# A change to a kernel

A Trainium2 kernel in raw Bass. Each change is traced through the code before it is run; then its result is given, and at the end why.

## The inputs

From the reference program:

~~~python
D_MODEL = 1024
BATCH = 1
SEQ = 256
DEPTH = 1
MIX_WIDTH = D_MODEL
HEAD_DIM = 64
SWA_Q_HEADS = 8
SWA_KV_HEADS = 2
SWA_GROUP = SWA_Q_HEADS // SWA_KV_HEADS
WINDOW = 128
BLOCK = 128
DIFF_HEADS = 4
DIFF_VDIM = 2 * HEAD_DIM
Q_BLOCK = 128
SWA_Q_COLS = SWA_Q_HEADS * HEAD_DIM
SWA_KV_COLS = SWA_KV_HEADS * HEAD_DIM
DIFF_QK_COLS = DIFF_HEADS * 2 * HEAD_DIM
DIFF_V_COLS = DIFF_HEADS * DIFF_VDIM
IN_COLS = SWA_Q_COLS + 2 * SWA_KV_COLS + 2 * DIFF_QK_COLS + DIFF_V_COLS
SWA_OUT = SWA_Q_HEADS * HEAD_DIM
DIFF_OUT = DIFF_HEADS * DIFF_VDIM
MEM_LEN = 256
CROSS_HEADS = 4
CROSS_HEAD_DIM = D_MODEL // CROSS_HEADS
D_FF = 4 * D_MODEL
ROPE_THETA = 10000.0
NORM_EPS = 1e-5
DEPTH_2 = 2
D_FF_2 = 2816
N_EVEN = (DEPTH_2 + 1) // 2
N_ODD = DEPTH_2 // 2
N_ADA = 9
EPS = 1e-6
NEG_INF = -1e30
CONV_WIDTH = 512
CONV_GROUPS = 8
CONV_TAPS = 3
MLA_HEADS = 8
MLA_NOPE = 64
MLA_ROPE = 32
MLA_V = 64
Q_LORA = 256
KV_LORA = 128
HY_IN = 3 * CONV_WIDTH + Q_LORA + KV_LORA + MLA_ROPE
def setup_inputs(seed=0):
    out = dict(first_inputs(seed))
    for name, value in second_inputs(seed + 1).items():
        if name != "x":
            out[name + "_2"] = value
    return out
def setup_inputs(seed=0):
    import zlib
    import numpy as np
    out = dict(_drawn_inputs(seed))
    spreads = {}
    factors = {'g_mix': 3.006,
     'sinks': 7.919,
     'lambda_q1': 3.711,
     'lambda_k2': 8.0,
     'g_diff': 4.324,
     'g_cross': 8.0,
     'g_mem': 8.0,
     'g_mlp': 3.185,
     'g_final': 2.747,
     'norm_g_2': 5.022,
     'final_g_2': 8.43,
     'hy_q_norm_2': 60.353,
     'hy_kv_norm_2': 64.0,
     'nsa_cmp_pe_2': 57.976,
     'nsa_gate_b_2': 64.0,
     'nsa_cmp_w1_2': 3.115}
    for name, (base, spread) in spreads.items():
        noise = np.random.default_rng([zlib.crc32(name.encode()), seed]).standard_normal(out[name].shape)
        drawn = base * np.exp(spread * noise) if base else spread * noise
        out[name] = __import__('jax').numpy.asarray(drawn.astype(out[name].dtype))
    for name, factor in factors.items():
        out[name] = (out[name] * factor).astype(out[name].dtype)
    return out
~~~

## The kernel

This version passes the check below. Parts that the changes do not touch are left out, as marked.

~~~python
import itertools
import math
from contextlib import ExitStack
import numpy as np
import concourse.bass as bass
from concourse import mybir
F32 = mybir.dt.float32
F32R = mybir.dt.float32r
I32 = mybir.dt.int32
ALU = mybir.AluOpType
ACT = mybir.ActivationFunctionType
AX = mybir.AxisListType
P = 128
S = 256
NT = S // P
D = 1024
KC = D // P
# ... lines 18 to 38 left out
NC = (S - 32) // 16 + 1
# ... lines 40 to 42 left out
class Turns:
    def __init__(self):
        self.who = []
    def add(self, who):
# ... lines 47 to 56 left out
class Plan:
# ... lines 58 to 85 left out
        self.ada_open = []
        self.ada_t = None
        self.ada_done = {}
        self.ada_closed = 0
# ... lines 90 to 100 left out
        self.slots.append(dict(n=WIDE if self.wide else RING, zc=self.zc_left))
# ... lines 102 to 106 left out
        last, zc = [None] * WIDE, None
# ... lines 108 to 143 left out
        for c0, w_, to in blocks:
# ... lines 145 to 180 left out
        last = self.groups[-1]["g"]
        return dict(w=wv, gate=gate, k0=k0, banks=[2 * ((last + 1 + nb) % 2) for nb in range(2)],
                    taken=[last - 1 + nb for nb in range(2)])
# ... lines 184 to 205 left out
        return dict(acc0=acc0, low=low, host=host, banks=[[o["banks"][nb] + tt for nb in range(2)] for tt in range(NT)], gate=o["gate"])
# ... lines 207 to 252 left out
        return dict(kind="edge_post", edge=st, splits=self.tick(b - 2, b + 1))
# ... lines 254 to 261 left out
        st.update(squares=dict(self.n_squares), rstd=[self.n_rstd - 1, self.n_rstd])
# ... lines 263 to 269 left out
    def norm_turn(self, st, col0=0, width=None, **to):
        st = dict(st, col0=col0, width=width or st["width"], lo0=self.norm_rounds, hi0=self.n_hi, **to)
# ... lines 272 to 281 left out
    def gate(self, layer, m):
        self.n_gates += 1
        self.ada_needed(layer, m)
        last = max(self.ada_done[layer, 2 * m + i] for i in range(2))
        self.stage("gate", last=last, t=self.T.add("A"), need=self.x_ready, n=self.n_gates, layer=layer, m=m)
# ... lines 287 to 300 left out
    def ada_needed(self, layer, part):
        assert self.ada_closed >= layer * ADA_N + 2 * (part + 1)
    def ada_until(self, units):
        self.ada_room = units
    def ada_unit(self):
        out = []
        for m in list(self.ada_open):
            m["age"] += 1
            out += self.ada_step(m)
        latest = self.ada_open[-1] if self.ada_open else None
        if self.ada_todo and self.ada_room >= 6 and (latest is None or latest["age"] >= self.ada_every[self.ada_n % 2]):
            out += self.ada_start()
        self.ada_room -= 1
        return out
    def ada_step(self, m):
# ... lines 316 to 333 stand in the diff
            m = self.ada_open[0]
            m["age"] += 1
            out += self.ada_step(m)
        return out
    def ada_start(self):
        layer, b = self.ada_todo.pop(0)
        m = dict(layer=layer, b=b, n=self.ada_n, age=0, scores=len(self.groups), norms=self.norm_seen)
        self.ada_n += 1
        self.ada_open.append(m)
        return [("ada_in", dict(m, h=0))]
    def mlp(self, kind, w_up, w_down, n, hb, gate, name):
# ... lines 345 to 357 left out
        def up(i, fills, tts, **kw):
# ... lines 359 to 361 left out
            return ("up", dict(dict(k0=k0, nk=ups[i], u=us[i], fills=fills, tts=tts, cs=range(ups[i]),
# ... lines 363 to 368 left out
        def hid_turn(tt, fills, base):
            t = self.T.add("AD")
            return t, ("hidT", dict(tt=tt, t=t, fill=fills[tt], base=base))
        double = kind == "swiglu"
        for j in range(n):
            e, us = [], {}
            fills = [self.U.add("D"), self.U.add("D")]
            base = 2 * (j % 2) if double else 0
# ... lines 377 to 418 left out
        return dict(acc0=acc0, low=low, host=host, banks=[[2 * tt + nb for nb in range(2)] for tt in range(NT)],
                    gate=gate and (self.n_gates, gate[2]))
    def mlp_tail(self, j, down_unit, downs, t_last, fills, last_base, base, hid_turn):
        e, low, host = [], dict(splits=None, skip=0), {}
        def down(u, i, t, base, tts, free, final=False, nbs=(0, 1), **kw):
            e.append(("down", dict(dict(k0=sum(downs[:i]), base=base, nk=downs[i], u=u, t=t, tts=tts, free=free,
                                        splits=[], final=final, nbs=nbs), **kw)))
        if len(downs) == 1:
            before, now = [down_unit(k, 0, downs[0]) for k in (j, j + 1)]
# ... lines 428 to 485 left out
    def attend(which, turned, w, gate, nest, k0=0, late=None):
# ... lines 487 to 530 left out
    for layer in range(2):
# ... lines 532 to 657 left out
def attention_turns(p, spec, nest):
    inner = {}
    for i in range(len(spec) + 3):
        if 1 <= i <= len(spec):
            g = spec[i - 1]
            n = (len(g["turn"]) + 3) // 4
            g["rounds"] = [p.T.add("A") for k in range(n)]
# ... lines 665 to 667 left out
        if 2 <= i < len(spec) + 2:
            spec[i - 2]["fill"] = p.U.add("D")
# ... lines 670 to 672 left out
def build(nc, A, out):
    p = make_plan(A)
    ctx = ExitStack()
    with ctx:
        def sb(name, shape, dt=F32):
            return ctx.enter_context(nc.sbuf_tensor(name, [P] + shape, dt))
        def sem(name):
            return ctx.enter_context(nc.semaphore(name))
# ... lines 681 to 686 left out
        aT = sb("aT", [KC, S], F32R)
        aTl = sb("aTl", [KC, S], F32R)
# ... lines 689 to 691 left out
        qT = sb("qT", [8, S])
        kz = sb("kz", [12, S])
        sp = sb("sp", [2, 1024])
        pT = sb("pT", [2, 8, P])
        tmp = sb("tmp", [2, 512])
        gbc = sb("gbc", [D])
        prow = sb("prow", [4, P])
# ... lines 699 to 705 stand in the diff
        causal_r = sb("causal_r", [P], F32R)
        band_r = sb("band_r", [S], F32R)
        cmask = sb("cmask", [NT, NC])
        cneg = sb("cneg", [NT, NC])
        prm = sb("prm", [N_PRM])
        prm2 = sb("prm2", [176])
        mod = sb("mod", [2, 72])
        msc = sb("msc", [3, 8])
        cact = sb("cact", [KC])
# ... lines 715 to 736 left out
        dsk = sb("dsk", [3, 2, 4])
        sums = sb("sums", [3, 8])
        rinv = sb("rinv", [3, 8])
        rg = sb("rg", [3, 8])
# ... lines 741 to 746 stand in the diff
        wide = sb("wide", [2, UNIT], F32R)
        vcb = kz[:, 10:12, :]
        gain = kz[:, 0:4, :].rearrange("p a b -> p (a b)")
        R, Rl = [[t[:, 2 * kv:2 * kv + 2, :].rearrange("p a (b c) -> p (a b) c", c=32) for kv in range(2)]
# ... lines 751 to 756 left out
        def tbank(n):
            return ps[:, 6 + n % 2, :]
        def sbank(g):
            return ps[:, 2 * (g % 2):2 * (g % 2) + 2, :].rearrange("p a b -> p (a b)")
        w_raw = [sem(f"w_raw{i}") for i in range(RING)]
# ... lines 762 to 768 stand in the diff
        mem_loaded, small_loaded = sem("mem_loaded"), sem("small_loaded")
        prm_loaded, gain_loaded = sem("prm_loaded"), sem("gain_loaded")
        consts_set = sem("consts_set")
        cact_ready, trig_ready, ang_ready = sem("cact_ready"), sem("trig_ready"), sem("ang_ready")
        lam_sums, lam_exps = sem("lam_sums"), sem("lam_exps")
        ss_act, ss_dve, rstd_ready = sem("ss_act"), sem("ss_dve"), sem("rstd_ready")
        root_ready, back_ready = sem("root_ready"), sem("back_root_ready")
        xn_act, xn_dve, xt_ready = sem("xn_act"), sem("xn_dve"), sem("turned_scaled")
        xg_ready, out_act, out_dve = sem("xg_ready"), sem("out_act"), sem("out_dve")
        nhi_ready, nlo_ready = sem("norm_hi_ready"), sem("norm_lo_ready")
        x_ready = sem("x_ready")
        z_roped, v_done, g_done = sem("z_roped"), sem("vector_steps"), sem("pool_steps")
        s_ready, s_taken, m_ready = sem("scores_ready"), sem("scores_taken"), sem("max_ready")
        p_ready, p_mixed, o_stored = sem("probs_ready"), sem("probs_mixed"), sem("o_stored")
        r_ready = sem("act_part_ready")
        dn_ss, dn_r, dn_done = sem("diff_ss"), sem("diff_rstd"), sem("diff_normed")
        gate_kept, gbc_loaded = sem("gate_kept"), sem("gbc_loaded")
        conv_y, conv_hi = sem("conv_y"), sem("conv_hi")
        conv_done, packed, kz_zero = sem("conv_done"), sem("packed"), sem("kz_zero")
        cmp_gathered, masks_set, gdiff_ready = sem("cmp_gathered"), sem("masks_set"), sem("gdiff_ready")
        cmp_r, cmp_rhi, cmp_rlo = sem("cmp_rows"), sem("cmp_rows_hi"), sem("cmp_rows_lo")
        gl_ready, gates_ready, stored = sem("gate_logits"), sem("gates_ready"), sem("stored")
        T, U = p.T, p.U
        first_stage = p.stages[0]
        def wait_used(eng, u, j):
            kind = p.used[u(j if isinstance(j, int) else 2)][0]
            eng.wait_ge({"w": w_used, "u": u_ready, "t": t_ready, "acc": acc_done}[kind], at(j, lambda j: p.used[u(j)][1]))
        def wait_emptied(eng, turns, n, j=0):
            n_ = n(j if isinstance(j, int) else 2)
            for who, s in (("A", t_act if turns is T else u_act), ("D", t_dve if turns is T else u_dve)):
# ... lines 799 to 806 left out
        def half(t, tt, h):
# ... lines 808 to 810 left out
        def square_dst(key, st, tt, h):
            return z[:, tt, D + 512 * h:D + 512 * h + 512] if key == "g" else half(xn, tt, h)
# ... lines 813 to 817 left out
        def edge_args(st, c):
# ... lines 819 to 822 left out
            layer, part_ = st["shift"]
# ... lines 824 to 913 left out
        def o_columns(st, r):
            c0 = st["chunk0"]
            if st.get("tiles"):
                return (slice(None), slice(c0, c0 + 4), slice(r * P, (r + 1) * P)), P
            return (slice(None), slice(c0 + 2 * r, c0 + 2 * r + 2), slice(None)), S
# ... lines 919 to 929 left out
        def wait_hi(act, u):
            act.wait_ge(w_raw[u % RING], arrived[u])
            if p.slots[u]["last"] is not None:
                wait_used(act, lambda j: p.slots[u]["last"], 0)
            if p.slots[u]["zc"]:
                fill, conv = p.slots[u]["zc"]
                act.wait_ge(u_ready, fill + 1)
# ... lines 937 to 942 left out
        def split_hi_half(act, units, i, first=None):
            for u in units:
                n = words(u) // 2
                c = slice(n * i, n * i + n)
# ... lines 947 to 951 left out
                elif first is not None:
                    ins.then_inc(first, 1)
        def split_lo(dve, units):
            for u in units:
                dve.wait_ge(w_hi, u + 1)
# ... lines 957 to 963 stand in the diff
            for tt in range(NT):
                sy.dma_start(x[:, tt], A["x"][0, tt * P:(tt + 1) * P, :]).then_inc(x_loaded[tt], 16)
            for u, (src, a, b, _) in enumerate(p.units):
                slot = u % RING
# ... lines 968 to 979 left out
            for tt in range(NT):
                for h in range(2):
# ... lines 982 to 985 left out
                    sy.dma_start(out[0, tt * P:(tt + 1) * P, 512 * h:512 * h + 512], half(xn, tt, h)).then_inc(stored, 16)
            sy.wait_ge(stored, 16 * 2 * NT)
        @block.tensor
        def _(pe):
# ... lines 990 to 993 left out
            def turn(t, items, rows=P):
                wait_free(pe, T, lambda j: t)
                for k, (src, col, kp) in enumerate(items):
                    m = src.shape[-1]
                    last = pe.transpose(tbank(t)[0:m, col:col + kp], src, ident[0:kp, 0:kp])
                last.then_inc(t_ready, 1)
# ... lines 1000 to 1004 left out
            def params(st):
                pe.wait_ge(consts_set, 2)
                warm(20)
                pe.wait_ge(prm_loaded, 16 * N_PRM_DMA)
                pe.wait_ge(consts_set, N_CONST)
# ... lines 1010 to 1012 left out
            def norm_turn(st):
# ... lines 1014 to 1026 left out
                for r, t in enumerate(st["rounds"]):
# ... lines 1028 to 1030 left out
                    some(r, 1).then_inc(t_ready, 1)
# ... lines 1032 to 1058 left out
            def linear(st):
# ... lines 1060 to 1062 left out
                for b, (n0, w, parts, fills, to, post) in enumerate(st["blocks"]):
# ... lines 1064 to 1066 left out
                    for i, tt in order:
                        part = parts[i]
                        u, k0, per, end = part["u"], part["k0"], part["per"], part["end"]
                        cols = slice(part["off"], part["off"] + w)
# ... lines 1071 to 1076 left out
                        if to == "conv":
                            for c in range(2):
                                cols = slice((2 * tt + c) * P, (2 * tt + c + 1) * P)
# ... lines 1080 to 1102 left out
                        for what, m in part["ev"]:
                            if what == "ada_out":
                                ada_out(m)
                            elif what == "stage":
                                handle(m)
            def handle(st):
                if st["kind"] in table:
# ... lines 1110 to 1122 stand in the diff
                    for what, e, get in events(st, j):
                        if what == "hidT":
                            tt = e["tt"]
                            wait_emptied(pe, U, lambda j: e["fill"])
                            turn(e["t"], [(hid(tt)[:, c * P:(c + 1) * P], c * P, P) for c in range(hb // P)])
                        elif what == "hidP":
                            wait_emptied(pe, U, lambda j: e["fill"])
                            turn(e["t"], [(hid(tt)[:, (2 * e["pair"] + c) * P:(2 * e["pair"] + c + 1) * P], c * S + tt * P, P)
                                          for c in range(2) for tt in range(NT)])
                        elif what == "up":
                            use(lambda j: e["u"])
                            wv, wl = [t.rearrange("p (a b) -> p a b", b=512) for t in (hi_of(e["u"]), lo_of(e["u"]))]
                            for tt in e["tts"]:
                                if e["k0"] == 0:
                                    wait_free(pe, U, lambda j: e["fills"][tt])
                                for c in e["cs"]:
                                    kc = e["k0"] + c
                                    end = kc == KC - 1
                                    if j == 0:
                                        wait_left(st, kc, tt)
                                    last = three(ubank(e["fills"][tt]), aT[:, kc, tt * P:(tt + 1) * P],
                                                 aTl[:, kc, tt * P:(tt + 1) * P], wv[:, c], wl[:, c],
                                                 kc == 0, kc == KC - 1)
# ... lines 1146 to 1149 left out
                        elif what == "down":
# ... lines 1151 to 1157 left out
                            for c, tt, nb in order:
                                kc = e["base"] + e["k0"] + c
# ... lines 1160 to 1333 left out
            def cmp_hid(st):
                for kv, (u, t) in enumerate(zip(st["units"], st["rounds"])):
# ... lines 1336 to 1342 left out
                    last.then_inc(t_ready, 1)
# ... lines 1344 to 1347 left out
            def cmp_out(st):
                kv = st["kv"]
                for t in st["rounds"]:
# ... lines 1351 to 1358 left out
                    last.then_inc(t_ready, 1)
            def gate(st):
                pe.wait_ge(t_dve, T.emptied("D", st["last"]))
# ... lines 1362 to 1368 left out
        def _(act):
# ... lines 1370 to 1398 left out
            def edge_scale(st, tt):
# ... lines 1400 to 1402 left out
                act.activation(half(xn, tt, 1), src, ACT.Copy, scale=rstd[:, n, tt:tt + 1]).then_inc(xn_act, 1)
# ... lines 1404 to 1412 left out
            def edge_columns(st, tt):
# ... lines 1414 to 1416 left out
                def first_chunk():
                    act.wait_ge(t_ready, t1 + 1)
# ... lines 1419 to 1434 left out
            def edge(st):
# ... lines 1436 to 1448 left out
                if st["acc"] is None:
# ... lines 1450 to 1452 left out
                    act.wait_ge(t_dve, 1)
                    act.activation(cact[:, :], prm[:, C_COL:C_COL + KC], ACT.Silu).then_inc(cact_ready, 1)
# ... lines 1455 to 1473 left out
            def norm_stats(st):
                n, src, dst = st["n"], src_of(st), norm_dst(st)
                wait_src(act, st, 0)
                if st["turn"] > 2:
                    act.wait_ge(t_ready, st["turn"])
# ... lines 1479 to 1498 left out
            def ada_loaded_by(m):
                if any(w["n"] == m["n"] and w["h"] == m["q0"] // 4 for w in waiting):
                    ada_ask()
            def ada_load(m):
                if m["scores"]:
                    act.wait_ge(s_ready, m["scores"])
                    act.wait_ge(nlo_ready, m["norms"])
# ... lines 1506 to 1512 stand in the diff
            def linear(st):
                for n0, w, parts, fills, to, post in st["blocks"]:
                    if post:
                        handle(post)
                    for part in parts:
# ... lines 1518 to 1535 left out
                        for what, m in part["ev"]:
                            if what == "ada_in":
                                ada_ask(m)
                            elif what == "ada_q" and m["q0"] % 4 == 0:
# ... lines 1540 to 1547 left out
            def mlp(st):
                nk = st["hb"] // P
                def body(j):
                    for what, e, get in events(st, j):
# ... lines 1552 to 1554 left out
                        if what == "hidT":
                            act.wait_ge(t_ready, e["t"] + 1)
# ... lines 1557 to 1559 left out
                        elif what == "hidP":
                            act.wait_ge(t_ready, e["t"] + 1)
                            act.activation(hT[:, 2 * e["pair"]:2 * e["pair"] + 2, :].rearrange("p a b -> p (a b)"),
                                           tbank(e["t"]), ACT.Copy).then_inc(t_act, 1)
# ... lines 1564 to 1582 left out
            def turns_of(st):
                for t, dst in zip(st["rounds"], transposes(st)[1]):
                    if "A" in T.who[t]:
                        act.wait_ge(t_ready, t + 1)
# ... lines 1587 to 1589 left out
            def o_T(st):
                if st["ready"] == "diff":
                    act.wait_ge(gdiff_ready, 1)
                for r, t in enumerate(st["rounds"]):
                    to, b = o_columns(st, r)
                    act.wait_ge(t_ready, t + 1)
# ... lines 1596 to 1614 left out
            def probs_out(g):
                for r, t in enumerate(g["rounds"]):
                    m = len(g["turn"][4 * r:4 * r + 4])
                    act.wait_ge(t_ready, t + 1)
                    act.activation(pT[:, g["g"] % 2, 4 * r:4 * r + m, :].rearrange("p a b -> p (a b)"),
                                   tbank(t)[:, 0:m * P], ACT.Copy).then_inc(t_act, 1)
            def attend(st):
                gs = st["groups"]
                act.wait_ge(t_ready, st["turned"][-1] + 1)
# ... lines 1624 to 1627 left out
                for i in range(len(gs) + 3):
                    if st["ahead"] <= i < len(gs):
                        exps(gs[i])
                    if 1 <= i <= len(gs):
                        g = gs[i - 1]
                        if i >= 3:
                            act.wait_ge(u_ready, gs[i - 3]["fill"] + 1)
# ... lines 1635 to 1658 left out
            def cmp_hid(st):
                for kv, t in enumerate(st["rounds"]):
                    split_hi(act, st["splits"][kv])
                    act.wait_ge(t_ready, t + 1)
                    act.activation(hid_rows[0:32, kv, :], tbank(t)[0:32, 0:P], ACT.Silu).then_inc(t_act, 1)
            def cmp_turn(st):
                for kv, t in enumerate(st["rounds"]):
                    act.wait_ge(t_ready, t + 1)
                    act.activation(hidc[:, kv, :], tbank(t)[:, 0:32], ACT.Copy).then_inc(t_act, 1)
                act.activation(dsk[:, 0, 1, 0:1], dsk[:, 0, 0, 0:1], ACT.Exp)
            def gate(st):
                act.wait_ge(t_ready, st["t"] + 1)
                if st["n"] > 1:
                    act.wait_ge(gate_kept, 16 * (st["n"] - 1))
                act.activation(grow[0:8, :], tbank(st["t"])[0:8, 0:P], ACT.Copy).then_inc(t_act, 1)
# ... lines 1674 to 1681 left out
        def _(dve):
# ... lines 1683 to 1690 left out
            def params(st):
                r0, r1 = st["rounds"]
                dve.wait_ge(t_ready, r0 + 1)
                dve.tensor_copy(prm[:, :], tbank(r0)[:, 0:N_PRM]).then_inc(t_dve, 1)
                dve.wait_ge(t_ready, r1 + 1)
                dve.tensor_copy(prm2[:, :], tbank(r1)[:, 0:176]).then_inc(t_dve, 1)
# ... lines 1697 to 1704 left out
            def edge_sum(st, tt, nb):
                acc, xs = st["acc"], half(x, tt, nb)
                if acc["gate"]:
                    dve.wait_ge(v_done, gated[tt, nb])
                    dve.tensor_tensor(xs, half(xn, tt, nb), xs, ALU.add).then_inc(x_ready, 1)
                    return
                dve.wait_ge(acc_done, acc["acc0"] + 2 * tt + nb + 1)
                dve.tensor_tensor(xs, ACC[:, acc["banks"][tt][nb], :], xs, ALU.add).then_inc(x_ready, 1)
                if st["rescale"] and tt == 0:
                    edge_gain_first(st, tt, nb)
            def edge_gain_first(st, tt, nb):
                dve.wait_ge(gain_loaded, 16)
                dve.wait_ge(x_ready, st["added"][tt][nb])
                dve.tensor_tensor(gained(tt, nb), half(x, tt, nb), gbc[:, 512 * nb:512 * nb + 512], ALU.mult).then_inc(x_ready, 1)
# ... lines 1719 to 1721 left out
            def edge_rescale(st, tt):
                n = st["g"]["n"]
                dve.wait_ge(back_ready, tt + 1)
                for h in range(2):
                    dve.tensor_scalar(half(x, tt, h), gained(tt, h), rstd[:, n, tt:tt + 1], None, ALU.mult).then_inc(x_ready, 1)
            def edge_scale(st, tt):
# ... lines 1728 to 1730 left out
                dve.tensor_scalar(half(xn, tt, 0), src, rstd[:, n, tt:tt + 1], None, ALU.mult).then_inc(xn_dve, 1)
# ... lines 1732 to 1736 left out
            def edge_q0(st, tt):
                t = st["turns"][tt][0]
                dve.wait_ge(t_ready, t + 1)
# ... lines 1740 to 1747 left out
                ins.then_inc(t_dve, 1)
                for k in range(2):
                    edge_low(st, k, 2 * k, 2, tt)
            def edge_last(st):
# ... lines 1752 to 1758 left out
                dve.tensor_scalar(half(xn, 1, 0), half(z, 1, 0), rstd[:, st["x"]["n"], 1:2], None, ALU.mult).then_inc(out_dve, 1)
            def edge_gain(st, tt, h):
                dve.wait_ge(gain_loaded, 32)
                dve.wait_ge(x_ready, st["added"][tt][h])
                dve.tensor_tensor(half(z, tt, h), half(x, tt, h), gain[:, 512 * h:512 * h + 512], ALU.mult).then_inc(xg_ready, 1)
            def edge(st):
# ... lines 1765 to 1767 left out
                if st["mod"]:
                    layer, k = st["mod"]
                    dve.wait_ge(t_dve, T.emptied("D", st["mod_last"]))
# ... lines 1771 to 1786 left out
                half = st["low"].get("half")
# ... lines 1788 to 1808 left out
            def split_lo_part(u, i, half=None):
                n = words(u) // 2
                c = slice(n * i, n * i + n)
                if half and i == 0:
                    dve.wait_ge(w_half, half)
                else:
                    dve.wait_ge(w_hi, u + 1)
                ins = dve.tensor_tensor(lo_of(u)[:, c], raw_of(u)[:, c], hi_of(u)[:, c].bitcast(F32), ALU.subtract)
# ... lines 1817 to 1830 left out
            def tables():
                dve.wait_ge(small_loaded, 16 * N_SMALL)
                for i in range(2):
                    link(dve.tensor_tensor(lam2[:, i, :], lamb[:, 2 * i, :], lamb[:, 2 * i + 1, :], ALU.mult))
                    dve.tensor_reduce(lam[:, 2 + i:3 + i], lam2[:, i, :], AX.X, ALU.add).then_inc(lam_sums, 1)
# ... lines 1836 to 1840 left out
            def norm_stats(st):
                n, src, dst = st["n"], src_of(st), norm_dst(st)
                wait_src(dve, st, 1)
                if st["turn"] > 2:
                    dve.wait_ge(t_ready, st["turn"])
# ... lines 1846 to 1851 left out
            def norm_split(st):
# ... lines 1853 to 1865 left out
                for r, t in enumerate(st["rounds"]):
                    m = min(2, w // P - 2 * r)
                    dve.wait_ge(t_ready, t + 1)
                    if st["lo0"] + r >= 2:
                        dve.wait_ge(nlo_ready, st["lo0"] + r - 1)
                    for c in range(m):
                        k = 2 * r + c
                        k += st["col0"]
                        ins = dve.tensor_scalar(tmp[:, (st["lo0"] + r) % 2, c * S:(c + 1) * S],
                                                tbank(t)[:, c * S:(c + 1) * S], prm[:, i + k:i + k + 1], None, ALU.mult)
                        if c < m - 1:
                            continue
                        ins.then_inc(t_dve, 1)
# ... lines 1879 to 1882 left out
            def rope(x1, x2, cos, sin, shape, last):
# ... lines 1884 to 1888 left out
                return [lambda: step(dve.tensor_tensor(t1, x1, cos, ALU.mult)),
# ... lines 1890 to 1893 left out
                        lambda: last(dve.tensor_tensor(x2, t1, t3, ALU.add))]
# ... lines 1895 to 1908 left out
            def ada_terms(m):
                n = m["n"]
                if n == 0 and m["q0"] == 0:
                    dve.wait_ge(cact_ready, 1)
                for q in range(m["q0"], m["q0"] + 2):
                    w, c = araw[q // 4][:, q % 4, :], cact[:, q:q + 1]
                    if q % 4 == 0:
                        dve.wait_ge(ada_loaded[q // 4], 16 * (n + 1))
                    if q == 0:
# ... lines 1918 to 1933 stand in the diff
                    dve.wait_ge(trig_ready, 1)
                    wait_emptied(dve, U, lambda j: st["side"])
                    jobs = rope_first()
                for n0, w, parts, fills, to, post in st["blocks"]:
                    if post:
                        handle(post)
                    for part in parts:
                        split_lo(dve, part["splits"])
                        for job in jobs[:2]:
                            job()
                        jobs = jobs[2:]
# ... lines 1945 to 1950 stand in the diff
                            elif what == "tables":
                                tables()
                            elif what == "stage":
                                handle(m)
                for job in jobs:
                    job()
            def mlp(st):
                nk = st["hb"] // P
                def body(j):
                    for what, e, get in events(st, j):
                        if what in ("up", "down") and not e.get("later"):
                            split_lo(dve, e["splits"])
                        if what == "hidT":
                            to, k0 = slice(e["tt"] * P, (e["tt"] + 1) * P), e["base"]
                            dve.wait_ge(t_act, T.emptied("A", e["t"]))
                            dve.tensor_tensor(hTl[:, k0:k0 + nk, to], tbank(e["t"])[:, 0:nk * P].rearrange("p (a b) -> p a b", b=P),
                                              hT[:, k0:k0 + nk, to].bitcast(F32), ALU.subtract).then_inc(t_dve, 1)
                        elif what == "hidP":
                            hi, lo = [t[:, 2 * e["pair"]:2 * e["pair"] + 2, :].rearrange("p a b -> p (a b)") for t in (hT, hTl)]
                            dve.wait_ge(t_act, T.emptied("A", e["t"]))
                            dve.tensor_tensor(lo, tbank(e["t"]), hi.bitcast(F32), ALU.subtract).then_inc(t_dve, 1)
                        elif what == "up" and e["k0"] + e["cs"][-1] == KC - 1:
                            for tt in e["tts"]:
                                dve.wait_ge(r_ready, st["r0"] + NT * j + tt + 1)
                                bank = ubank(e["fills"][tt])
                                if st["mlp"] == "relu2":
                                    ins = dve.scalar_tensor_tensor(hid(tt), bank, 0.0, part(tt), ALU.max, ALU.mult)
                                else:
                                    ins = dve.tensor_tensor(hid(tt)[:, 0:HB2], bank[:, HB2:2 * HB2],
                                                            part(tt)[:, 0:HB2], ALU.mult)
                                ins.then_inc(u_dve, 1)
                        elif what == "low" and e["i"] == 0:
                            for u in e["low"]["splits"]:
# ... lines 1984 to 1989 stand in the diff
                            handle(e)
                run_steps(dve, st, body)
            def turns_of(st):
                for t, dst in zip(st["rounds"], transposes(st)[1]):
                    if "D" in T.who[t]:
                        dve.wait_ge(t_ready, t + 1)
                        for i, (to, r0, n, c0, c1) in enumerate(dst):
                            ins = dve.tensor_copy(to, view(tbank(t)[r0:r0 + n, c0:c1], to))
                        ins.then_inc(t_dve, 1)
            def o_T(st):
                for r, t in enumerate(st["rounds"]):
                    to, b = o_columns(st, r)
                    bank = tbank(t).rearrange("p (a b) -> p a b", b=b)
                    dve.wait_ge(t_act, T.emptied("A", t))
                    if st["ready"] == "diff":
                        dve.wait_ge(gdiff_ready, 1)
                        ins = dve.scalar_tensor_tensor(aTl[to], bank, gdiff[:, 0:1], aT[to].bitcast(F32), ALU.mult, ALU.subtract)
                    else:
                        ins = dve.tensor_tensor(aTl[to], bank, aT[to].bitcast(F32), ALU.subtract)
                    ins.then_inc(t_dve, 1)
            def smax(g, prev):
# ... lines 2011 to 2013 left out
                if prev is not None and not g["psum"]:
                    dve.wait_ge(t_ready, prev["rounds"][-1] + 1)
# ... lines 2016 to 2027 left out
                else:
                    dve.tensor_tensor(s_, ps_, mask.unsqueeze(1).broadcast_to([P, nh, s_.shape[2]]),
                                      ALU.add).then_inc(s_taken, 1)
                    dve.wait_ge(s_taken, g["taken"])
                link(dve.tensor_reduce(rmax[:, b, 0:nh], s_, AX.X, ALU.max))
# ... lines 2033 to 2038 left out
                if kind == "swa":
# ... lines 2040 to 2042 left out
                    ins = dve.tensor_tensor(dsk[:, b, 0, :], sink[:, h0:h0 + 4], negm[:, b, 0:4], ALU.add)
                ins.then_inc(m_ready, 1)
            def after(g):
# ... lines 2046 to 2059 left out
                if kind == "diff":
# ... lines 2061 to 2063 left out
                    for i in range(2):
# ... lines 2065 to 2067 left out
                        ins = dve.scalar_tensor_tensor(p0, p0, rinv[:, b, 2 * i:2 * i + 1], p1, ALU.mult, ALU.add)
# ... lines 2069 to 2078 left out
            def o_out(g):
# ... lines 2080 to 2096 left out
                if to is not o:
                    dve.wait_ge(u_dve, U.emptied("D", f))
                    dve.tensor_tensor(o, o, to, ALU.add).then_inc(o_stored, 1)
            def attend(st):
                gs = st["groups"]
                dve.wait_ge(t_ready, st["turned"][-1] + 1)
# ... lines 2103 to 2106 left out
                for i in range(len(gs) + 3):
# ... lines 2108 to 2111 left out
                    if 1 <= i <= len(gs):
                        g = gs[i - 1]
                        if i >= 4:
                            dve.wait_ge(u_dve, U.emptied("D", gs[i - 4]["fill"]))
# ... lines 2116 to 2124 left out
            def diff_sums(st):
                tt = st["tt"]
                od = xn[:, tt, 512:D]
                dve.wait_ge(u_dve, U.emptied("D", st["fill"]))
                link(dve.tensor_tensor(tmp[:, tt, :], od, od, ALU.mult))
                dve.tensor_reduce(dss[:, 0, 4 * tt:4 * tt + 4], tmp[:, tt, :].rearrange("p (h d) -> p h d", d=P),
                                  AX.X, ALU.add).then_inc(dn_ss, 1)
# ... lines 2132 to 2178 left out
            def cmp_rows(st):
                wait_emptied(dve, U, lambda j: st["after"])
                dve.tensor_tensor(gates[:, :, :], z[:, :, 1792:1840], gateb[:, :].unsqueeze(1).broadcast_to([P, NT, 48]),
                                  ALU.add).then_inc(gl_ready, 1)
                wait_emptied(dve, T, lambda j: st["keys"])
                for kv in range(2):
# ... lines 2185 to 2191 left out
                    dve.tensor_tensor(blocks, blocks, prm2[:, 144 + 16 * kv:160 + 16 * kv].unsqueeze(2).broadcast_to(
                        [P, 16, 2 * NC]), ALU.add).then_inc(cmp_r, 1)
# ... lines 2194 to 2201 left out
            def cmp_out(st):
                kv = st["kv"]
                for t in st["rounds"]:
                    bank = tbank(t)
                    dve.wait_ge(t_ready, t + 1)
# ... lines 2207 to 2217 left out
                    ins.then_inc(t_dve, 1)
# ... lines 2219 to 2221 left out
            table = dict(edge=edge, edge_post=edge_post, norm_stats=norm_stats, norm_rows=norm_rows, norm_split=norm_split,
# ... lines 2223 to 2230 left out
        def _(pool):
# ... lines 2232 to 2234 left out
            def const(ins, wait=False):
                n_set[0] += 1
                ins.then_inc(consts_set, 1)
                if wait:
                    pool.wait_ge(consts_set, n_set[0])
# ... lines 2240 to 2246 stand in the diff
            const(pool.memset(cmask[:, :, :], 1.0), True)
            const(pool.affine_select(out=causal[:, P:S], in_=causal[:, P:S], compare_op=ALU.is_ge, fill=NEG, base=0,
                                     pattern=[[-1, P]], channel_multiplier=1))
            const(pool.affine_select(out=band[:, P:S], in_=band[:, P:S], compare_op=ALU.is_ge, fill=NEG, base=0,
                                     pattern=[[-1, P]], channel_multiplier=1))
            const(pool.affine_select(out=band[:, 0:P], in_=band[:, 0:P], compare_op=ALU.is_gt, fill=NEG, base=0,
                                     pattern=[[1, P]], channel_multiplier=-1))
            for tt in range(NT):
                const(pool.affine_select(out=cmask[:, tt, :], in_=cmask[:, tt, :], compare_op=ALU.is_ge, fill=0.0,
                                         base=tt * P - 31, pattern=[[-16, NC]], channel_multiplier=1), tt == 1)
            const(pool.tensor_scalar(cneg[:, :, :], cmask[:, :, :], -1.0, -NEG, ALU.add, ALU.mult))
            const(pool.memset(kz[:, :, :], 0.0))
            const(pool.memset(kcz[:, :, :], 0.0), True)
            assert n_set[0] == N_CONST
# ... lines 2261 to 2265 left out
            def root(st, tt):
                e = st["x"]
                m = ms[:, 0, tt:tt + 1]
                if st["rescale"]:
                    g, v = st["g"], ms[:, 1, tt:tt + 1]
                    pool.wait_ge(ss_act, g["squares"][tt][1])
                    g_step(pool.tensor_scalar(v, ss[:, g["n"], tt, 0:1], ss[:, g["n"], tt, 1:2], g["eps"], ALU.add, ALU.add))
                    g_step(pool.tensor_scalar(m, v, e["eps"], ss[:, e["n"], tt, 0:1], ALU.mult, ALU.add))
                pool.wait_ge(ss_act, e["squares"][tt][1])
                other = m if st["rescale"] else ss[:, e["n"], tt, 0:1]
                g_step(pool.tensor_scalar(ms[:, 0, tt:tt + 1], ss[:, e["n"], tt, 1:2], other, 0.0 if st["rescale"] else e["eps"],
                                          ALU.add, ALU.add))
# ... lines 2278 to 2287 left out
            root(p.stages[1], 1)
            small(sink[:, :], A["sinks"][0].partition_broadcast(P))
            small(gateb[:, :], A["nsa_gate_b_2"][0].partition_broadcast(P))
            for i in range(2):
# ... lines 2292 to 2297 stand in the diff
                    pool.wait_ge(squares, st["squares"][who])
                    g_step(pool.tensor_scalar(ms[:, n % 2, tt:tt + 1], ss[:, n, tt, 0:1], 1.0 / st["width"],
                                              st["eps"], ALU.mult, ALU.add))
                    pool.tensor_tensor(rstd[:, n, tt:tt + 1], ms[:, n % 2, tt:tt + 1], mhalf[:, 0:1], ALU.pow
# ... lines 2302 to 2306 left out
            def turns_less(c):
                g_step(pool.tensor_scalar(flat(kc_), flat(kk), -c, None, ALU.mult))
                g_step(pool.tensor_tensor(flat(ang), flat(kc_), flat(ang), ALU.add))
            def tables():
                pool.wait_ge(small_loaded, 16 * N_SMALL)
# ... lines 2312 to 2317 left out
                for k in range(2):
                    n = g_count(pool.tensor_scalar(flat(kk[:, k]), flat(ang[:, k]), 1 / TWO_PI, 0.25 if k == 0 else 0.0, ALU.mult, ALU.add))
                pool.wait_ge(g_done, n)
                g_step(pool.tensor_scalar(flat(kk), flat(kk), MAGIC, None, ALU.add))
                g_step(pool.tensor_scalar(flat(kk), flat(kk), -MAGIC, None, ALU.add))
                for c in (C1, C2):
                    turns_less(c)
                g_step(pool.tensor_scalar(flat(ang[:, 0]), flat(ang[:, 0]), math.pi / 2, None, ALU.add))
# ... lines 2326 to 2334 left out
            def handle(st):
                if st is p.stages[-2]:
# ... lines 2337 to 2339 left out
                elif st["kind"] == "edge":
                    if st["acc"] is None:
# ... lines 2342 to 2393 left out
~~~

## The check

Each version is built for the chip and then run in the instruction-level simulator with its race detector on. The run must end, and the outputs must be finite and agree with the reference within bounds. A version can fail by a data race, a semaphore race, a deadlock, NaN or inf, wrong values, a read of memory that it has not written, or a refusal by the build. The simulator fills memory that was never written with NaN and refuses most reads of bytes that still belong to an earlier tile.

## Change 1, to the kernel above

~~~diff
--- before.py
+++ after.py
@@ -316,18 +316,22 @@
         if m["age"] == 1:
             return [("ada_in", dict(m, h=1))]
         if 2 <= m["age"] <= 5:
-            return [("ada_q", dict(m, q0=2 * (m["age"] - 2), prev=self.ada_t))]
-        if 7 <= m["age"] <= 8:
-            return self.ada_out(m, m["age"] - 7)
+            return [("ada_q", dict(m, q0=2 * (m["age"] - 2)))]
+        if m["age"] == 6:
+            return [("ada_red", dict(m, prev=self.ada_t))]
+        if m["age"] == 7:
+            return self.ada_out(m)
         return []
-    def ada_out(self, m, half):
+    def ada_out(self, m):
+        self.ada_open.remove(m)
+        self.ada_closed += 1
+        if m["b"] % 2 == 0:
+            return []
         t = self.T.add("D")
         self.ada_t = t
-        if half:
-            self.ada_open.remove(m)
-            self.ada_closed += 1
-            self.ada_done[m["layer"], m["b"]] = t
-        return [("ada_out", dict(m, half=half, t=t))]
+        for i in range(2):
+            self.ada_done[m["layer"], m["b"] - i] = t
+        return [("ada_out", dict(m, t=t))]
     def ada_flush(self):
         out = []
         while self.ada_open:
@@ -699,7 +703,7 @@
         prm_rows, ab_rows, pe_rows = prow[:, 0, :], prow[:, 1:3, :], prow[:, 3, :]
         asum = prow[:, :, :].rearrange("p a b -> p (a b)")
         ident = sb("ident", [P])
-        ones = sb("ones", [P])
+        quad = sb("quad", [P])
         causal = sb("causal", [S])
         band = sb("band", [S])
         ident_r = sb("ident_r", [P], F32R)
@@ -741,6 +745,7 @@
         w2s = sb("w2s", [2, P])
         hidc = sb("hidc", [2, 32])
         hid_rows = sb("hid_rows", [2, P])
+        asum32 = sb("asum32", [2, 16])
         kcz = sb("kcz", [2, 2 * NC])
         with nc.sbuf_tensor("zc", [P, NT, 2048], F32) as zc:
             pass
@@ -762,7 +767,7 @@
         w_hi, w_lo, w_used, acc_done = sem("w_hi"), sem("w_lo"), sem("w_used"), sem("acc_done")
         w_half = sem("w_half")
         ada_loaded, ada_sum = [sem(f"ada_loaded{i}") for i in range(2)], sem("ada_sum")
-        ada_mid = sem("ada_terms")
+        ada_mid, ada_red, quad_set = sem("ada_terms"), sem("ada_blocks_summed"), sem("quad_set")
         t_ready, t_act, t_dve = sem("t_ready"), sem("t_act"), sem("t_dve")
         u_ready, u_act, u_dve = sem("u_ready"), sem("u_act"), sem("u_dve")
         x_loaded = [sem(f"x_loaded{i}") for i in range(NT)]
@@ -957,7 +962,7 @@
                 dve.tensor_tensor(lo_of(u), raw_of(u), hi_of(u).bitcast(F32), ALU.subtract).then_inc(w_lo, 1)
         araw = [t.rearrange("p a b -> p (a b)").rearrange("p (a b) -> p a b", b=ADA_W)
                 for t in (qT[:, :, :], pT[:, :, :, :].rearrange("p a b c -> p (a b) c"))]
-        N_PRM_DMA, N_SMALL, N_CONST = 13, 14, 15
+        N_PRM_DMA, N_SMALL, N_CONST = 13, 14, 14
         block = ctx.enter_context(nc.Block())
         @block.sync
         def _(sy):
@@ -1110,13 +1115,12 @@
                     table[st["kind"]](st)
             def ada_out(m):
                 t = m["t"]
-                pe.wait_ge(ada_sum, m["n"] + 1)
+                if m["n"] == 1:
+                    pe.wait_ge(quad_set, 5)
+                pe.wait_ge(ada_red, m["n"] + 1)
                 wait_free(pe, T, lambda j: t)
-                for c in range(2):
-                    k = 2 * m["half"] + c
-                    last = pe.matmul(tbank(t)[:, c:c + 1], asum[:, k * P:(k + 1) * P], ones[:, 0:1],
-                                     start=True, stop=True)
-                last.then_inc(t_ready, 1)
+                pe.matmul(tbank(t)[:, 0:32], quad[:, :], asum32[:, :, :].rearrange("p a b -> p (a b)"),
+                          start=True, stop=True).then_inc(t_ready, 1)
             def mlp(st):
                 hb = st["hb"]
                 def body(j):
@@ -1506,7 +1510,7 @@
                 if m["n"] and m["h"]:
                     act.wait_ge(ada_sum, m["n"])
                 elif m["n"]:
-                    act.wait_ge(ada_mid, (KC - 1) * (m["n"] - 1) + 5)
+                    act.wait_ge(ada_mid, KC * (m["n"] - 1) + 5)
                 h, c0 = m["h"], m["b"] * ADA_W
                 wv = A["ada_w_2"][m["layer"]].rearrange("(k p) n -> p k n", p=P)
                 act.dma_start(araw[h], wv[:, 4 * h:4 * h + 4, c0:c0 + ADA_W]).then_inc(ada_loaded[h], 16)
@@ -1918,16 +1922,25 @@
                         ins = dve.tensor_scalar(w, w, c, None, ALU.mult)
                     else:
                         before = araw[(q - 1) // 4][:, (q - 1) % 4, :]
-                        dve.wait_ge(ada_mid, (KC - 1) * n + q)
-                        if q == KC - 1 and m["prev"] is not None:
-                            dve.wait_ge(t_ready, m["prev"] + 1)
-                        ins = dve.scalar_tensor_tensor(asum if q == KC - 1 else w, w, c, before, ALU.mult, ALU.add)
-                    ins.then_inc(ada_sum if q == KC - 1 else ada_mid, 1)
+                        dve.wait_ge(ada_mid, KC * n + q)
+                        ins = dve.scalar_tensor_tensor(w, w, c, before, ALU.mult, ALU.add)
+                    ins.then_inc(ada_mid, 1)
+            def ada_blocks(m):
+                n = m["n"]
+                dve.wait_ge(ada_mid, KC * n + KC)
+                dve.transpose(asum, araw[1][:, 3, :]).then_inc(ada_sum, 1)
+                if n % 2 == 0 and m["prev"] is not None:
+                    dve.wait_ge(t_ready, m["prev"] + 1)
+                dve.wait_ge(ada_sum, n + 1)
+                dve.tensor_reduce(asum32[:, n % 2, :], asum.rearrange("p (a b) -> p a b", b=32), AX.X, ALU.add).then_inc(ada_red, 1)
             def ada_out(m):
                 dve.wait_ge(t_ready, m["t"] + 1)
-                c = 4 * m["b"] + 2 * m["half"]
-                dve.tensor_tensor(mod[:, m["layer"], c:c + 2], tbank(m["t"])[:, 0:2],
-                                  prm2[:, c + 72 * m["layer"]:c + 72 * m["layer"] + 2], ALU.add).then_inc(t_dve, 1)
+                c = 4 * (m["b"] - 1)
+                for q in range(4):
+                    to = slice(32 * q, 32 * q + 32)
+                    ins = dve.tensor_tensor(mod[to, m["layer"], c:c + 8], tbank(m["t"])[to, q:32:4],
+                                            prm2[to, c + 72 * m["layer"]:c + 72 * m["layer"] + 8], ALU.add)
+                ins.then_inc(t_dve, 1)
             def linear(st):
                 jobs = []
                 if st["side"] is not None:
@@ -1945,6 +1958,8 @@
                         for what, m in part["ev"]:
                             if what == "ada_q":
                                 ada_terms(m)
+                            elif what == "ada_red":
+                                ada_blocks(m)
                         for what, m in part["ev"]:
                             if what == "ada_out":
                                 ada_out(m)
@@ -1984,6 +1999,8 @@
                                 split_lo_part(u, 0, e["low"]["half"])
                         elif what == "ada_q":
                             ada_terms(e)
+                        elif what == "ada_red":
+                            ada_blocks(e)
                         elif what == "ada_out":
                             ada_out(e)
                         elif what == "stage":
@@ -2240,7 +2257,6 @@
             const(pool.memset(ident[:, :], 0.0), True)
             const(pool.affine_select(out=ident[:, :], in_=ident[:, :], compare_op=ALU.not_equal, fill=1.0, base=0,
                                      pattern=[[-1, P]], channel_multiplier=1))
-            const(pool.memset(ones[:, :], 1.0))
             const(pool.memset(mhalf[:, :], -0.5))
             const(pool.memset(causal[:, :], 0.0))
             const(pool.memset(band[:, :], 0.0))
@@ -2292,6 +2308,12 @@
                 small(w2s[:, 0, i * HD:(i + 1) * HD], A["nsa_cmp_w2_2"][0, 0])
             small(w2s[:, 1, 0:HD], A["nsa_cmp_w2_2"][0, 1])
             pool.dma_start(gbc[:, :], A["g_final"].partition_broadcast(P)).then_inc(gain_loaded, 16)
+            pool.memset(quad[:, :], 0.0).then_inc(quad_set, 1)
+            for q in range(4):
+                pool.wait_ge(quad_set, q + 1)
+                pool.affine_select(out=quad[:, :].rearrange("p (a b) -> p a b", b=32), in_=quad[:, :].rearrange("p (a b) -> p a b", b=32),
+                                   compare_op=ALU.not_equal, fill=1.0, base=-32 * q, pattern=[[0, 4], [-1, 32]],
+                                   channel_multiplier=1).then_inc(quad_set, 1)
             def rms(st):
                 n = st["n"]
                 for tt, (who, squares) in enumerate((("A", ss_act), ("D", ss_dve))):
~~~

### Trace

1. Hunks in order.
- Plan: `ada_q` loses `prev`; a new `ada_red` event comes at age 6; `ada_out` comes once at age 7, and takes a T turn only for odd `b`, filling `ada_done` for `b` and `b-1`.
- SBUF: `ones` [128] is replaced by `quad` [128]; `asum32` [2,16] is added before `kcz`.
- Semaphores: `ada_red` and `quad_set` are added; `N_CONST` goes from 15 to 14.
- PE `ada_out`: one matmul, `quad` by `asum32`, into `tbank(t)[:, 0:32]`.
- ACT: the load wait becomes `KC * (m["n"] - 1) + 5`.
- DVE: q=7 stays in `araw[1][:, 3]`; `ada_blocks` does a transpose and a reduce; `ada_out` does four 32-partition adds into `mod`; dispatch is added in linear and mlp.
- Pool: the `ones` memset is removed; `quad` is built by five instructions.

2. Is the arithmetic the same column sum? For 32x32 blocks, the transpose gives `asum[32Q+j, 32a+i] = w[32Q+i, 32a+j]`. Reducing the last 32 gives `asum32[32Q+j, par, a]`, the sum over quadrant Q of column 32a+j. `quad[p,m]` is 1 where p and m agree modulo 32, so the matmul gives on every row m the full sum of column 32a + m%32, at bank column 16*par + a. The old layout puts column 128k+32q+j on partition 32q+j of chunk k, so a = 4k+q. The slice `q:32:4` takes q, q+4, up to q+28: eight entries, four of each parity. For q=3 it is 3, 7, ..., 31. The destination `c = 4*(b-1)` to c+8 puts even b first. This closes if n and b have the same parity. `self.ada_todo.pop(0)` with `n=self.ada_n` gives that for in-order lists and an even count per layer; `ada_needed` compares `ada_closed` with `layer * ADA_N + 2*(part+1)`, which supposes that the units are closed in order, and 72 chunks at 4 per unit is 18.

3. Bounds: the last b is 17, so c = 64 and c+8 = 72, the end of `mod`'s row. In `prm2`, 64+72+8 = 144 of 176. The operands of each add start on partition 32q on all three sides, with one PSUM input and one SBUF input. `asum32` is [128,32] as moving operand and `quad` [128,128] as stationary, fp32, as the removed matmul also was; 32 fp32 columns fit one bank. The transpose is SBUF to SBUF with both dimensions multiples of 32, as the Trainium skill's DMA page requires of its 32x32 blocks.

4. Who writes `quad` before PE reads it? The Pool memset gives `quad_set` 1. For q=0..3 each select waits for q+1 and increments, ending at 5. The expression is p - 32q - b; `not_equal` keeps the rest and fills 1.0 at p = 32q+b, for each of four a. The wait before each select covers the GPSIMD caution that program order is not a barrier. PE waits for 5 at n==1, which is the first odd unit and so the first `ada_out`. Later units inherit it on the same queue. Closed.

5. Constants: ident 2, mhalf 3, causal 4, band 5, cmask 6, three selects 9, two cmask selects 11, cneg 12, kz 13, kcz 14. That equals the new `N_CONST`. The wait `consts_set, 2` lies before the removed item. Whether a left-out line names `ones` cannot be seen.

6. `ada_mid` now counts 8 per unit. For n=0: q=1 waits for 1, q=7 for 7, and the transpose for 8. For n=1: q=1 waits for 9, the transpose for 16. ACT's half-0 load for n=1 waits for 5, when q=4 has read `araw[0]`'s last row. For n=35 it waits for 277, which is 34*8+5. The half-1 load waits for `ada_sum` n, now raised by the transpose, which is the last reader of `araw[1]`. Closed.

7. Hazards on `asum` and `asum32`. The reduce waits for `ada_sum >= n+1`, so its read follows the transpose's completion; the skill says same-engine read-after-write needs that. Could transpose n overwrite `asum` under reduce n-1? Both are on the FIFO DVE, the reduce is issued earlier, and unit n's eight terms with their waits stand before the transpose unless units overlap; even then `KC*n+KC` needs q=7 of unit n, which is issued at age 5 of n, after age 6 of n-1 when the gap is at least one tick. Closed.
For `asum32`: reduce n=2 waits for `prev`, the turn of pair (0,1), before writing parity 0. Reduce 3 writes parity 1 after that same wait in DVE order. `prev` is read from `self.ada_t` at age 6 of the even unit; the older odd unit is stepped first and has reached age 7. PE waits for `ada_red` n+1, both halves. Closed.

8. T turns: one t per pair, and `then_inc` is on the last of the four adds, so the bank is freed after the four. `ada_done` is the same t for both units, so `gate`'s `max` and its wait on `T.emptied("D", st["last"])` cover all eight chunks. An even unit closes without output, but `ada_needed` asks for an even closed count. Closed.

9. Does the new tick cause a cycle? DVE sums at age 6; PE consumes at age 7, a tick later; DVE handles `ada_red` before `ada_out` within a part. ACT's half-1 load of unit n needs the transpose of n-1, formerly q=7 at age 5. If ACT issued that load while n-1 is at age 5, and DVE then needed ACT for later splits, a cycle would result. `ada_every` and the body of `ada_ask` are left out; `waiting` shows that loads may be held back until `ada_q` with q0=4, when n-1 has long passed age 6 for a gap of three or more. No cycle is shown.

10. Lifetime of `pT`: `araw[1]` lies in `pT`, and its last read moves from age 5 to age 6. `self.ada_room >= 6` with a decrement in the same call leaves five more ticks, ages 1 to 5. Does age 6 then fall after attention reuses `pT`? `ada_flush` steps every open unit up to age 7, including `ada_red`; where it is called is left out. If it closes the stretch before attention, DVE's later maxima follow the transpose in order, and ACT's `probs_out` follows those. If it is not called there, the transpose would read probabilities. This is the open place.

11. Space: `quad` equals `ones`, and `asum32` adds 128 bytes per partition; it is allocated before `zc`, so it is outside the overlaid range. A total cannot be formed. The printed list with the two new semaphores stays below the 256 on the core, of which some are reserved.

12. Weighing: the arithmetic, counts, operands and hazards of the printed lines close. The riskiest new access is the transpose's read of `araw[1][:, 3, :]`, closed on DVE by `dve.wait_ge(ada_mid, KC * n + KC)` and against reload by `act.wait_ge(ada_sum, m["n"])`; its distance to attention rests on the unseen call of `ada_flush`. No fault follows from the printed lines, so the forecast is a pass, with a late read of `pT` or a load cycle as the leading alternatives.

Verdict before the run: it passes the check (chance of passing: 66 in 100).

### Result

The version failed with a data race.

~~~text
RaceCondition: Single-core race (core 0)
WRITE(qT) without proper synchronization with prior op READ(qT) which is DVE instruction #201, but this WRITE is only synchronized with DVE instructions through #199.
Prior Instruction I-11455 : DVE TensorScalarPtr wait:S[ada_terms]>=17 out=[dt.float32@qT_set+512:[[2048, 128], [1, 512]]] in=[dt.float32@qT_set+512:[[2048, 128], [1, 512]], dt.float32@cact_set+1:[[8, 128], [1, 1]], dt.float32@qT_set:[[2048, 128], [1, 512]]] op0=AluOpType.mult reverse0=False op1=AluOpType.add reverse1=False apply_transpose=False is_tensor_scalar_addr=False is_scalar_tensor_tensor=True is_tensor_tensor_scan=False negate_second_output=False  update:S[ada_terms]++1
Current Instruction I-9027 : ACT Activation wait:S[t_ready]>=37 out=[dt.float32@qT_set:[[2048, 128], [1, 512]]] in=[dt.float32@ps_set+3072:[[4096, 128], [1, 512]], 0, 1, 0] func=ActivationFunctionType.Copy  update:S[t_act]++1
~~~

## Trying a fix

The message sets an ACT copy into the first 512 columns of `qT`, waiting for `t_ready` 37, against DVE #201. That instruction waits for `ada_terms` 17 = 8*2 + 1, so it is q=1 of unit n=2 and reads q=0's product in `araw[0]`, which is `qT`. ACT is ordered only after #199. Formerly each unit's `ada_out` made PE wait for `ada_sum`, so later `t_ready` counts covered its terms. The new `return []` for even `b` removes that wait: step 8 counts turns and `mod`, but misses this order. Likely unit 2 closes before the copy without its odd partner. A repair must restore a PE wait per unit. Waiting for `ada_red` also covers the reads of `pT` and `prow`.

~~~diff
--- before.py
+++ after.py
@@ -327,5 +327,5 @@
         self.ada_closed += 1
         if m["b"] % 2 == 0:
-            return []
+            return [("ada_out", dict(m, t=None))]
         t = self.T.add("D")
         self.ada_t = t
@@ -1116,7 +1116,9 @@
             def ada_out(m):
                 t = m["t"]
+                pe.wait_ge(ada_red, m["n"] + 1)
+                if t is None:
+                    return
                 if m["n"] == 1:
                     pe.wait_ge(quad_set, 5)
-                pe.wait_ge(ada_red, m["n"] + 1)
                 wait_free(pe, T, lambda j: t)
                 pe.matmul(tbank(t)[:, 0:32], quad[:, :], asum32[:, :, :].rearrange("p a b -> p (a b)"),
@@ -1935,4 +1937,6 @@
                 dve.tensor_reduce(asum32[:, n % 2, :], asum.rearrange("p (a b) -> p a b", b=32), AX.X, ALU.add).then_inc(ada_red, 1)
             def ada_out(m):
+                if m["t"] is None:
+                    return
                 dve.wait_ge(t_ready, m["t"] + 1)
                 c = 4 * (m["b"] - 1)
~~~

At age 7 of every unit PE now waits for `ada_red` n+1, which follows all eight terms, the transpose and the reduce on DVE; later transposes carry that order through `t_ready` to ACT. Even units still take no turn and run no matmul. The wait stands where the old first `ada_out` stood, a tick after the reduce, so a cycle is unlikely. Left-out handling of `ada_out` events might not accept a `t` of None, and a second fault may have been hidden. Chance of passing: 79 in 100.

The patched version deadlocked.

~~~text
DeadlockException: Deadlock detected!
simulate(): machine quiescent with 8 timeline(s) still parked — deadlock:
  Core 0: ACT waits for DVE, DVE waits for ACT.
  Core 0: ACT is stuck at I-9442 (DMACopy, kernel.py:1518): ada_sum (Sem110) is 10 and must be >= 11. DVE I-11991 (StreamTranspose, kernel.py:1933) would add 1, but comes 2 instructions after I-11987, where DVE is stuck; 25 more instructions would add to it.
  Core 0: DVE is stuck at I-11987 (TensorTensor, kernel.py:1998): act_part_ready (Sem155) is 18 and must be >= 19. ACT I-9445 (Activation, kernel.py:1579) would add 1, but comes 2 instructions after I-9442, where ACT is stuck; 85 more instructions would add to it.
[cut]
~~~

### A second try, on top of the first

The `qT` race no longer shows: the first patch removed that fault, and a later cycle now appears. ACT is parked on a DMA that needs `ada_sum` 11, the half-1 load of unit n=11 into `araw[1]`. DVE's transpose of n=10 would give it, but stands behind DVE's `up` product, which needs `act_part_ready` 19; ACT adds that only after the load. The change moved the last `ada_sum` increment from q=7 at age 5 to `ada_red` at age 6, likely the tick of this load, as step 9 feared. The message is cut, but names both sides. A repair must put the transpose back in the tick of q=7. Loosening ACT's wait would overwrite the transpose's input, so `ada_red` moves to age 5, directly behind the last `ada_q`.

~~~diff
--- before.py
+++ after.py
@@ -317,7 +317,8 @@
             return [("ada_in", dict(m, h=1))]
         if 2 <= m["age"] <= 5:
-            return [("ada_q", dict(m, q0=2 * (m["age"] - 2)))]
-        if m["age"] == 6:
-            return [("ada_red", dict(m, prev=self.ada_t))]
+            out = [("ada_q", dict(m, q0=2 * (m["age"] - 2)))]
+            if m["age"] == 5:
+                out.append(("ada_red", dict(m, prev=self.ada_t)))
+            return out
         if m["age"] == 7:
             return self.ada_out(m)
~~~

The transpose now raises `ada_sum` in the tick where q=7 did before the change, so DVE reaches it before ACT's load of the next tick. `ada_q` still precedes `ada_red` in both dispatches. `prev` is read one tick sooner; it stays right if the odd unit before has reached age 7, which a gap of two ticks gives. PE's wait at age 7 lies later. A further fault behind the cycle remains possible, in the values or in the reuse of `asum32`. Chance of passing: 82 in 100.

The patched version passed the check.

The run confirms that both faults are gone. The first patch was run alone and its run went past the racing copy; the second was not run without the first, and neither was run on a chip. The patches cure the faults: PE again waits for every unit, now for `ada_red`, and the transpose raises `ada_sum` at age 5. Both tries said what a repair must do, which is too strong: other waits that order each reuse of the buffers, or a later load on ACT, could also serve. It gives up the separate tick for the sum, so the even unit's reduce asks for `prev` a tick sooner. That the load falls in the next tick is a guess at left-out lines.

## Why change 1 failed

The Trainium skill's architecture page gives the deciding rule: engines run in parallel and are ordered only by semaphores, so unsynchronised access to the same memory is a real hazard. Before the change, `pe.wait_ge(ada_sum, m["n"] + 1)` ran for every unit and ordered its terms before PE's later `t_ready` counts; the `return []` for even units dropped it.

The second fault needs its own rule. ACT and DVE each take their instructions in program order, so no wait may ask for an increment that the other engine issues only behind its own wait for the waiter's later work. Before the change `ada_sum` rose with the term q=7 at age 5, ahead of that point.

On a chip the race could corrupt the modulation sums; not run.

The trace in hindsight. Step 8 went wrong: "An even unit closes without output, but `ada_needed` asks for an even closed count. Closed." It checked only who consumes the result. It assumed that dropping PE's event dropped no ordering, and step 1 did not list the lost PE wait on `ada_sum` for even units.

Step 10 asked the right kind of question, but only about `araw[1]` in `pT`, and only about the later transpose. The definition of `araw` names `qT` as well, and `turns_of` on ACT shows `act.wait_ge(t_ready, t + 1)` as its printed wait. Following `t_ready` back to PE would have shown no wait on DVE's even unit.

Step 9 saw the possible load cycle and set it aside because "No cycle is shown". The deadlock after the first try bore the concern out. The increment's move from age 5 to age 6 was in the diff, and the lines that could excuse it were left out.

Step 12 named a `pT` read and a load cycle as alternatives, but not the race on `qT`. Its claim that the hazards of the printed lines close was false: the diff prints both the old PE wait and the `return []` that drops it. The `pT` concern is met in the patched version by PE's wait on `ada_red`, which covers the transpose too, and by the transpose standing at age 5; the race detector reported nothing. The arithmetic of steps 2, 5 and 6 stands.

To carry over. When a change drops an engine's step for some iterations, list the semaphore wait inside that step and find which later increments of that engine relied on it, for every buffer the iteration reads or writes and another engine later reuses. When it moves an increment to a later step, check each waiter for work that the incrementing engine needs first.
